# A change to a kernel

A Trainium2 kernel in Tile. Each change is traced through the code before it is run; then its result is given, and at the end why.

## The inputs

From the reference program:

~~~python
D_MODEL = 1024
BATCH = 1
SEQ = 256
DEPTH = 2
GRID_W = 64
Q_BLOCK = 128
HEAD_DIM = 64
ROPE_THETA = 10000.0
EPS = 1e-6
NEG_INF = -1e30
A_HEADS = 8
A_KV_HEADS = 2
B_HEADS = 8
B_BRANCHES = ((128, 1), (512, 4), (2048, 16))
NUM_BUCKETS = 32
REL_MAX_DISTANCE = 1024
C_HEADS = 16
C_Q_RANK = 256
C_KV_RANK = 128
C_NOPE_DIM = 64
C_ROPE_DIM = 32
C_V_DIM = 64
D_FF = 4 * D_MODEL
A_Q_W = A_HEADS * HEAD_DIM
A_KV_W = A_KV_HEADS * HEAD_DIM
B_W = B_HEADS * HEAD_DIM
AB_IN_W = A_Q_W + 2 * A_KV_W + 3 * B_W
AB_OUT_IN = A_Q_W + B_W
C_DOWN_W = C_Q_RANK + C_KV_RANK + C_ROPE_DIM
C_QK_DIM = C_NOPE_DIM + C_ROPE_DIM
C_OUT_IN = C_HEADS * C_V_DIM
N_EVEN = (DEPTH + 1) // 2
N_ODD = DEPTH // 2
kernel_name = "hybrid_gqa_dilated_mla_encoder"
_drawn_inputs = setup_inputs
def setup_inputs(seed: int = 0) -> dict:
    key = jax.random.key(seed)
    ks = jax.random.split(key, 20)
    f32 = jnp.float32
    def w(k, shape, fan_in):
        return jax.random.normal(k, shape, f32) * (fan_in ** -0.5)
    def g(k, shape):
        return 1.0 + 0.02 * jax.random.normal(k, shape, f32)
    return {
        "x": jax.random.normal(ks[0], (BATCH, SEQ, D_MODEL), f32),
        "norm_mix_g": g(ks[1], (DEPTH, D_MODEL)),
        "norm_mlp_g": g(ks[2], (DEPTH, D_MODEL)),
        "ab_w_in": w(ks[3], (N_EVEN, D_MODEL, AB_IN_W), D_MODEL),
        "a_q_norm_g": g(ks[4], (N_EVEN, HEAD_DIM)),
        "a_k_norm_g": g(ks[5], (N_EVEN, HEAD_DIM)),
        "ab_w_out": w(ks[6], (N_EVEN, AB_OUT_IN, D_MODEL), AB_OUT_IN),
        "rel_bias": 0.2 * jax.random.normal(ks[7], (NUM_BUCKETS, B_HEADS), f32),
        "c_w_down": w(ks[8], (N_ODD, D_MODEL, C_DOWN_W), D_MODEL),
        "c_q_norm_g": g(ks[9], (N_ODD, C_Q_RANK)),
        "c_kv_norm_g": g(ks[10], (N_ODD, C_KV_RANK)),
        "c_w_uq": w(ks[11], (N_ODD, C_Q_RANK, C_HEADS * C_QK_DIM), C_Q_RANK),
        "c_w_ukv": w(ks[12], (N_ODD, C_KV_RANK, C_HEADS * (C_NOPE_DIM + C_V_DIM)), C_KV_RANK),
        "c_w_out": w(ks[13], (N_ODD, C_OUT_IN, D_MODEL), C_OUT_IN),
        "mlp_w1": w(ks[14], (DEPTH, D_MODEL, D_FF), D_MODEL),
        "mlp_w2": w(ks[15], (DEPTH, D_FF, D_MODEL), D_FF),
        "final_norm_g": g(ks[16], (D_MODEL,)),
    }
def setup_inputs(seed=0):
    import zlib
    import numpy as np
    out = dict(_drawn_inputs(seed))
    spreads = {}
    factors = {'norm_mix_g': 7.994,
     'a_q_norm_g': 8.0,
     'a_k_norm_g': 8.0,
     'c_q_norm_g': 8.0,
     'c_kv_norm_g': 8.0,
     'final_norm_g': 2.841}
    for name, (base, spread) in spreads.items():
        noise = np.random.default_rng([zlib.crc32(name.encode()), seed]).standard_normal(out[name].shape)
        drawn = base * np.exp(spread * noise) if base else spread * noise
        out[name] = __import__('jax').numpy.asarray(drawn.astype(out[name].dtype))
    for name, factor in factors.items():
        out[name] = (out[name] * factor).astype(out[name].dtype)
    return out
~~~

## The kernel

This version passes the check below.

~~~python
import math
from contextlib import ExitStack
import numpy as np
import concourse.bass as bass
import concourse.tile as tile
from concourse import mybir
from concourse._compat import with_exitstack
F32 = mybir.dt.float32
F32R = mybir.dt.float32r
AF = mybir.ActivationFunctionType
OP = mybir.AluOpType
AX = mybir.AxisListType
PSUM = bass.MemoryType.PSUM
DRAM = bass.MemoryType.DRAM
P = 128
D = 1024
S = 256
NT = S // P
KT = D // P
GRID_W = 64
EPS = 1e-6
NEG = -1e30
HA = 8
HB = 8
HC = 16
DFF = 4096
CW = 2048
BRANCHES = ((128, 1), (512, 4), (2048, 16))
NUM_BUCKETS = 32
REL_MAX_DISTANCE = 1024
G_MIX, G_MLP, G_CQ, G_CKV = 0, 16, 32, 34
N_G = 35
R_AQ, R_AK, R_FIN = 0, 64, 128
N_R = 128 + D
K_COSA, K_SINA, K_CS, K_KR, K_ID, K_FLIP = 0, 128, 256, 512, 768, 896
N_K = 1024
def shape_constants():
    f = np.float32
    def inv_freq(dim):
        return np.power(f(10000.0), -np.arange(0, dim, 2, dtype=f) / f(dim), dtype=f)
    row = np.repeat(np.arange(S // GRID_W, dtype=f), GRID_W)
    col = np.tile(np.arange(GRID_W, dtype=f), S // GRID_W)
    ang = np.concatenate([row[:, None] * inv_freq(32)[None], col[:, None] * inv_freq(32)[None]], 1)
    cosa, sina = np.cos(ang, dtype=f), np.sin(ang, dtype=f)
    cosa = np.concatenate([cosa, cosa], 1)
    sina = np.concatenate([-sina, sina], 1)
    angc = np.arange(S, dtype=f)[:, None] * inv_freq(32)[None]
    cosc, sinc = np.cos(angc, dtype=f), np.sin(angc, dtype=f)
    cosc = np.concatenate([cosc, cosc], 1).T
    sinc = np.concatenate([-sinc, sinc], 1).T
    c = np.zeros((P, N_K), f)
    for t in range(NT):
        rows = slice(t * P, (t + 1) * P)
        c[:, K_COSA + 64 * t:K_COSA + 64 * t + 64] = cosa[rows]
        c[:, K_SINA + 64 * t:K_SINA + 64 * t + 64] = sina[rows]
    c[0:64, K_CS:K_CS + S] = 1.0
    c[64:96, K_CS:K_CS + S] = cosc
    c[96:128, K_CS:K_CS + S] = sinc
    c[:, K_KR:K_KR + S] = np.concatenate([sinc, sinc, cosc, cosc], 0)
    c[:, K_ID:K_ID + P] = np.eye(P, dtype=f)
    c[:, K_FLIP:K_FLIP + P] = np.eye(P, dtype=f)[::-1]
    d = np.arange(-(S - 1), S)
    nb = NUM_BUCKETS // 2
    exact = nb // 2
    n = np.abs(d)
    nf = np.maximum(n, 1).astype(f)
    large = exact + (np.log(nf / f(exact)) / f(math.log(REL_MAX_DISTANCE / exact))
                     * f(nb - exact)).astype(np.int32)
    bucket = np.where(d > 0, nb, 0) + np.where(n < exact, n, np.minimum(large, nb - 1))
    count = np.zeros(d.shape, np.int64)
    for w, dil in BRANCHES:
        count += (n % dil == 0) & (n <= (w // (2 * dil)) * dil)
    oh = np.zeros((NUM_BUCKETS + 1, 2 * S), f)
    oh[bucket, np.arange(len(d))] = 1.0
    oh[NUM_BUCKETS, :len(d)] = np.where(count > 0, np.log(np.maximum(count, 1)), NEG)
    oh[NUM_BUCKETS, len(d):] = NEG
    return c, oh
def weight_chunks():
    order = [("qA", 0), ("qA", 1), ("kvA", 0)]
    order += [("qkB", i) for i in range(4)] + [("vB", 0), ("vB", 1)]
    order += [("outA", i) for i in range(4)]
    for l in range(2):
        if l == 1:
            order += [("down", 0), ("down", 1), ("uq", 0), ("ukv", 0), ("uq", 1)]
            order += [("outC", i) for i in range(4)]
        for u in range(17):
            if u < 16:
                order.append((f"w1_{l}", u))
            if u > 0:
                order.append((f"w2_{l}", u - 1))
    return order
RAW_BUFS, W_BUFS, LEAD = 3, 8, 1
ORDER = weight_chunks()
N_CH = len(ORDER)
def pack_weights(ab_w_in, ab_w_out, c_w_down, c_w_uq, c_w_ukv, c_w_out, mlp_w1, mlp_w2):
    win, wout = ab_w_in[0], ab_w_out[0]
    def kmajor(w):
        r, c = w.shape
        return w.reshape(r // P, P, c).transpose(1, 0, 2).reshape(P, -1)
    perm = np.concatenate([np.arange(64) + 64 * h for j in range(4) for h in (j, j + 4)])
    qa = win[:, :512][:, perm]
    kva, qb, kb, vb = win[:, 512:768], win[:, 768:1280], win[:, 1280:1792], win[:, 1792:2304]
    wout = np.concatenate([wout[:512][perm], wout[512:]], 0)
    kr = c_w_down[0][:, 384:]
    krs = np.concatenate([kr[:, 16:], kr[:, :16]], 1)
    down = np.concatenate([c_w_down[0][:, :384], krs, krs, kr, kr], 1)
    uq = c_w_uq[0].reshape(256, HC, 96)
    uq = np.concatenate([uq, uq[:, :, 80:96], uq[:, :, 64:80]], 2).reshape(256, HC * 128)
    ukv = c_w_ukv[0].reshape(128, HC, 2, 64).transpose(0, 2, 1, 3).reshape(128, 2048)
    out = np.zeros((N_CH, P, CW), np.float32)
    for i, (name, j) in enumerate(ORDER):
        if name == "qA":
            a = kmajor(qa[512 * j:512 * j + 512])
        elif name == "kvA":
            a = kmajor(kva)
        elif name == "qkB":
            half, which = divmod(j, 2)
            a = kmajor((qb, kb)[which][:, 256 * half:256 * half + 256])
        elif name == "vB":
            a = kmajor(vb[512 * j:512 * j + 512])
        elif name in ("outA", "outC"):
            w = wout if name == "outA" else c_w_out[0]
            kh, c = divmod(j, 2)
            a = kmajor(w[512 * kh:512 * kh + 512, 512 * c:512 * c + 512])
        elif name == "down":
            a = kmajor(down[512 * j:512 * j + 512])
        elif name == "uq":
            a = kmajor(uq[:, 1024 * j:1024 * j + 1024])
        elif name == "ukv":
            a = ukv
        elif name.startswith("w1"):
            a = kmajor(mlp_w1[int(name[3])][:, 256 * j:256 * j + 256])
        else:
            a = kmajor(mlp_w2[int(name[3])][256 * j:256 * j + 256])
        out[i] = a
    return out
@with_exitstack
def encoder(ctx: ExitStack, tc: tile.TileContext, x, xt, wall, gcol, grow, const, onehot, relb, out):
    nc = tc.nc
    cp = ctx.enter_context(tc.tile_pool(name="cp", bufs=1))
    wp = ctx.enter_context(tc.tile_pool(name="wp", bufs=1))
    ap = ctx.enter_context(tc.tile_pool(name="ap", bufs=1))
    sp = ctx.enter_context(tc.tile_pool(name="sp", bufs=4))
    ps = ctx.enter_context(tc.tile_pool(name="ps", bufs=1, space=PSUM))
    dp = ctx.enter_context(tc.tile_pool(name="dp", bufs=1, space=DRAM))
    def psum(tag, bufs):
        return ps.tile([P, 512], F32, name=tag, tag=tag, bufs=bufs)
    def mm_bank():
        return psum("mm", 4)
    def s_bank():
        return psum("s", 2)
    def t_bank():
        return psum("pt", 1)
    def o_bank():
        return psum("o", 1)
    def small(n, bufs=4):
        return sp.tile([P, n], F32, name=f"sm{n}", tag=f"sm{n}", bufs=bufs)
    def work():
        return sp.tile([P, 512], F32, name="work", tag="work", bufs=6)
    def halves(z):
        return z.rearrange("p (m t) -> p m t", m=2)
    raws, parts, done = {}, {}, set()
    at = {"take": 0, "piece": 0, "quarter": 0}
    def load(i, pieces=1):
        if i >= N_CH:
            return
        raws[i] = wp.tile([P, CW], F32, name="raw", tag="raw", bufs=RAW_BUFS)
        for q in range(pieces):
            s = slice(q * CW // pieces, (q + 1) * CW // pieces)
            nc.sync.dma_start(raws[i][:, s], wall[i, :, s])
    def split_piece():
        i, q = divmod(at["piece"], 4)
        n = 2 if ORDER[i][0][0] == "w" and ORDER[i][1] > 0 else 1
        at["piece"] += n
        if q % 2 == 0:
            parts[i, q // 2] = [wp.tile([P, CW // 2], F32R, name=z, tag=z, bufs=W_BUFS) for z in ("whi", "wlo")]
        hi, lo = parts[i, q // 2]
        raw = raws[i][:, 512 * q:512 * (q + n)]
        s = slice(512 * (q % 2), 512 * (q % 2 + n))
        nc.scalar.copy(hi[:, s], raw)
        nc.vector.tensor_tensor(lo[:, s], raw, hi[:, s].bitcast(F32), op=OP.subtract)
        if q + n == 4:
            load(i + RAW_BUFS)
    def pump(n=2):
        for _ in range(n):
            p = at["piece"]
            if p >= 4 * N_CH or p >= at["quarter"] + LEAD:
                return
            if p % 4 == 0 and p // 4 >= 4 and p // 4 - 4 not in done:
                return
            split_piece()
    def quarter(n=2):
        at["quarter"] += 1
        pump(n)
    def take(name, j, n, whole=True):
        i = at["take"]
        assert ORDER[i] == (name, j), (ORDER[i], name, j)
        at["take"] += 1
        while whole and at["piece"] < 4 * i + 4:
            split_piece()
        def operand(k, c=slice(None)):
            half, kk = divmod(k, n // 2)
            return tuple(z.rearrange("p (k c) -> p k c", k=n // 2)[:, kk, c] for z in parts[i, half])
        return i, operand
    ALL = slice(None)
    def cols(i, n=P):
        return slice(i * n, i * n + n)
    def mm3(out, a, b, first, last):
        (ah, al), (bh, bl) = a, b
        nc.tensor.matmul(out, ah, bh, start=first, stop=False)
        nc.tensor.matmul(out, ah, bl, start=False, stop=False)
        nc.tensor.matmul(out, al, bh, start=False, stop=last)
    def pair(z, *idx):
        return z[0][idx], z[1][idx]
    def tok(z, k, t):
        return pair(z, ALL, k, cols(t))
    g = cp.tile([P, N_G], F32, name="g")
    nc.sync.dma_start(g, gcol)
    warm = small(1)
    nc.vector.memset(warm, 0.0)
    nc.scalar.activation(warm, warm, AF.Exp)
    xT = ap.tile([P, KT, S], F32, name="xT", tag="OT0")
    xt_v = xt.rearrange("(k p) t -> p k t", p=P)
    def load_x(a, b):
        nc.sync.dma_start(xT[:, a:b], xt_v[:, a:b])
    raws[0] = wp.tile([P, CW], F32, name="raw", tag="raw", bufs=RAW_BUFS)
    for a, b, q in ((0, 1, 0), (1, 2, 1), (2, 4, 2), (4, 8, 4)):
        load_x(a, b)
        for q in range(q, min(b, 4)):
            nc.sync.dma_start(raws[0][:, cols(q, 512)], wall[0, :, cols(q, 512)])
    load(1, 2)
    load(2)
    kc = cp.tile([P, N_K], F32, name="kc")
    xh = cp.tile([P, NT, D], F32, name="xh")
    nc.sync.dma_start(kc, const)
    ident, flip = kc[:, K_ID:K_ID + P], kc[:, K_FLIP:K_FLIP + P]
    junk = cp.tile([P, 512], F32, name="junk")
    mhalf = cp.tile([P, 16], F32, name="mhalf")
    nc.gpsimd.memset(mhalf, -0.5)
    ones = cp.tile([P, P], F32, name="ones")
    nc.gpsimd.memset(ones, 1.0)
    hT = [ap.tile([P, KT, S], F32R, name=f"hT{i}", tag=f"hT{i}") for i in range(2)]
    def rsqrt(u, n, dst):
        y, z = (small(16)[:, :n] for _ in range(2))
        if len(u.shape) == 3:
            y, z, dst = (v.rearrange("p (t h) -> p t h", t=u.shape[1]) for v in (y, z, dst))
            m = mhalf[:, :n].rearrange("p (t h) -> p t h", t=u.shape[1])
        else:
            m = mhalf[:, :n]
        nc.gpsimd.tensor_tensor(y, u, m, op=OP.pow)
        nc.gpsimd.tensor_tensor(z, y, y, op=OP.mult)
        nc.gpsimd.tensor_tensor(z, z, u, op=OP.mult)
        nc.gpsimd.tensor_scalar(z, z, -0.5, 1.5, op0=OP.mult, op1=OP.add)
        nc.gpsimd.tensor_tensor(dst, y, z, op=OP.mult)
    def mean_square(name):
        part, u = small(4), cp.tile([P, NT], F32, name=f"u{name}")
        for t in range(NT):
            for c in range(2):
                nc.scalar.activation(junk, xh[:, t, cols(c, 512)], AF.Square,
                                     accum_out=part[:, 2 * c + t:2 * c + t + 1])
        nc.gpsimd.tensor_tensor(u, part[:, 0:2], part[:, 2:4], op=OP.add)
        nc.gpsimd.tensor_scalar(u, u, 1.0 / D, EPS, op0=OP.mult, op1=OP.add)
        return u
    def row_scales(bank, which, columns):
        for t in range(NT):
            dg = sp.tile([P, P], F32, name="dg", tag="dg", bufs=2)
            nc.vector.tensor_scalar(dg, ident, columns(t), None, op0=OP.mult)
            nc.tensor.matmul(bank[:, which * S + t * P:which * S + t * P + P], ones, dg, start=True, stop=True)
    def attention(heads, fill, dst):
        n = len(heads)
        sb, prob, sums, pts = {}, {}, {}, {}
        def scores(h):
            if h < n:
                sb[h] = s_bank()
                heads[h]["scores"](sb[h])
        def maxima(h):
            if h < n:
                prob[h] = sp.tile([P, NT, S], F32, name="prob", tag="prob", bufs=3)
                sums[h] = small(2)
                heads[h]["max"](h, sb[h], prob[h])
        def exps(h):
            if h < n:
                heads[h]["exp"](h, sb.pop(h), prob[h], sums[h])
        def norm(h):
            if h < n:
                r = small(2)
                nc.vector.reciprocal(r, sums[h])
                for i in range(NT):
                    nc.vector.tensor_scalar(prob[h][:, i], prob[h][:, i], r[:, i:i + 1], None, op0=OP.mult)
        scores(0)
        fill(-1, 0)
        maxima(0)
        exps(0)
        scores(1)
        fill(-1, 1)
        norm(0)
        maxima(1)
        exps(1)
        def values(j):
            ob = o_bank()
            for c in range(NT):
                for s in range(2):
                    nc.tensor.matmul(ob[64 * s:64 * s + 64, :S], heads[2 * j + s]["v"](c), pts[2 * j + s][:, cols(c, S)],
                                     start=c == 0, stop=c == NT - 1)
            nc.scalar.copy(dst[0][:, j], ob[:, :S])
            nc.vector.tensor_tensor(dst[1][:, j], ob[:, :S], dst[0][:, j].bitcast(F32), op=OP.subtract)
        for h in range(n):
            flipped = heads[h]["flip"]
            pt = t_bank()
            for c in range(NT):
                for i in range(NT):
                    q = NT - 1 - i if flipped else i
                    nc.tensor.transpose(pt[:, c * S + q * P:c * S + q * P + P], prob[h][:, i, cols(c)],
                                        flip if flipped else ident)
            pts[h] = sp.tile([P, 512], F32, name="pts", tag="pts", bufs=3)
            nc.scalar.copy(pts[h], pt)
            scores(h + 2)
            norm(h + 1)
            fill(h, 0)
            if h % 2 == 0 and h > 0:
                values(h // 2 - 1)
            maxima(h + 2)
            fill(h, 1)
            exps(h + 2)
        fill(n, 0)
        values(n // 2 - 1)
    def scaled_softmax(scale, nscale):
        nb = {}
        def mx(h, sb, p):
            m, nb[h] = small(2), small(2)
            nc.vector.reduce_max(m, halves(sb), axis=AX.X)
            nc.vector.tensor_tensor(nb[h], m, nscale, op=OP.mult)
        def ex(h, sb, p, l):
            for i in range(NT):
                nc.scalar.activation(p[:, i], sb[:, cols(i, S)], AF.Exp, bias=nb[h][:, i:i + 1],
                                     scale=scale[:, i:i + 1], accum_out=l[:, i:i + 1])
        return {"max": mx, "exp": ex, "flip": False}
    def residual(acc, t, c, scale=None):
        dst = xh[:, t, cols(c, 512)]
        with tc.high_priority():
            if scale is None:
                nc.vector.tensor_tensor(dst, acc, dst, op=OP.add)
            else:
                nc.vector.scalar_tensor_tensor(dst, acc, scale, dst, op0=OP.mult, op1=OP.add)
    def turn(c, t, gbase):
        with tc.high_priority():
            pt = t_bank()
            for q in range(4):
                nc.tensor.transpose(pt[:, cols(q)], xh[:, t, cols(4 * c + q)], ident)
            ks = slice(4 * c, 4 * c + 4)
            gt = work()
            gv, pv = (z.rearrange("p (k t) -> p k t", k=4) for z in (gt, pt))
            nc.vector.tensor_tensor(gv, pv, g[:, gbase + 4 * c:gbase + 4 * c + 4][:, :, None].to_broadcast([P, 4, P]),
                                    op=OP.mult)
            hi, lo = hT[0][:, ks, cols(t)], hT[1][:, ks, cols(t)]
            nc.scalar.copy(hi, gv)
            nc.vector.tensor_tensor(lo, gv, hi.bitcast(F32), op=OP.subtract)
    class Later:
        todo = None
        def put(self, *a):
            self.todo = a
        def flush(self):
            if self.todo is not None:
                turn(*self.todo)
                self.todo = None
    later = Later()
    def out_first(name, src, acc):
        for c in range(2):
            i, w = take(name, c, 4)
            acc[c] = [mm_bank() for _ in range(NT)]
            for k in range(4):
                for t in range(NT):
                    mm3(acc[c][t], tok(src, k, t), w(k), k == 0, False)
                if k == 3:
                    done.add(i)
                quarter()
                yield
    def out_second(name, src, acc, gbase):
        for c in range(2):
            i, w = take(name, 2 + c, 4)
            for t in range(NT):
                for k in range(4):
                    mm3(acc[c][t], tok(src, 4 + k, t), w(k), False, k == 3)
                    if k == 1:
                        quarter()
                        later.flush()
                if t == 1:
                    done.add(i)
                residual(acc[c][t], t, c)
                later.put(c, t, gbase)
                quarter()
    def mlp(l, final, store):
        h2, down_w = {}, {}
        acc = {}
        with tc.tile_pool(name=f"mlp{l}", bufs=3) as mp:
            if final:
                grw = mp.tile([P, D], F32, name="grw", bufs=1)
                nc.gpsimd.dma_start(grw, bass.AP(tensor=grow.tensor, offset=grow.offset + R_FIN,
                                                 ap=[[0, P], [1, D]]))
            def activate(u, banks):
                r = work()
                w = 512 // len(banks)
                for i, b in enumerate(banks):
                    nc.scalar.activation(r[:, cols(i, w)], b[:, :w], AF.Relu)
                nc.vector.tensor_tensor(r, r, r, op=OP.mult)
                hi = mp.tile([P, 2, S], F32R, name="h2h", tag="h2h")
                lo = mp.tile([P, 2, S], F32R, name="h2l", tag="h2l")
                nc.scalar.copy(hi, halves(r))
                nc.vector.tensor_tensor(lo, halves(r), hi.bitcast(F32), op=OP.subtract)
                h2[u] = (hi, lo)
            def rows(out, w, m, ks):
                for k in ks:
                    mm3(out, w(k, cols(m)), pair(hT, ALL, k), k == 0, k == 7)
            def up(u):
                i, w = take(f"w1_{l}", u, 8)
                hb = s_bank()
                for m in range(2):
                    for ks in (range(4), range(4, 8)):
                        rows(hb[:, cols(m, S)], w, m, ks)
                        if m == 1 and ks[0] == 4:
                            done.add(i)
                            activate(u, [hb])
                        quarter()
            def down(u, c, t):
                i, w = down_w[u]
                for k in range(2):
                    mm3(acc[c, t], tok(h2[u], k, t), w(k, cols(c, 512)), u + k == 0,
                        k == 1 and u == (14 if final and c == 1 else 15))
            first = [take(f"w1_{l}", 0, 8)]
            hb = [[s_bank() for _ in range(2)], [mm_bank() for _ in range(2)]]
            for ks in (range(4), range(4, 8)):
                for u in range(2):
                    if len(first) < 2 and u == 1:
                        first.append(take(f"w1_{l}", 1, 8))
                    for m in range(2):
                        rows(hb[u][m][:, :S], first[u][1], m, ks)
                        if m == 1 and ks[0] == 4:
                            done.add(first[u][0])
                            activate(u, hb[u])
                        quarter()
                        later.flush()
            rs2 = cp.tile([P, NT], F32, name=f"rs2{l}")
            nc.vector.reciprocal(rs2, mean_square(f"m{l}"))
            for c in range(2):
                for t in range(NT):
                    acc[c, t] = mm_bank()
            for u in range(2, 16):
                down_w[u - 2] = take(f"w2_{l}", u - 2, 2)
                for c in range(2):
                    for t in range(NT):
                        down(u - 2, c, t)
                        if (c, t) == (1, 1):
                            done.add(down_w[u - 2][0])
                        quarter()
                up(u)
            for u in (14, 15):
                down_w[u] = take(f"w2_{l}", u, 2)
            groups = [(c, t) for c in range(2) for t in range(NT)]
            if not final:
                for c, t in groups:
                    down(14, c, t)
                    quarter()
                    later.flush()
                    down(15, c, t)
                    if (c, t) == (1, 1):
                        done.update(down_w[u][0] for u in (14, 15))
                    residual(acc[c, t], t, c, rs2[:, t:t + 1])
                    later.put(c, t, G_MIX + KT)
                    quarter()
                return
            for t in range(NT):
                y = mp.tile([P, D], F32, name="y", tag="y", bufs=2)
                sq = small(4)
                def add(acc_part, lo, hi, t=t):
                    dst = xh[:, t, lo:hi]
                    nc.vector.scalar_tensor_tensor(dst, acc_part, rs2[:, t:t + 1], dst, op0=OP.mult, op1=OP.add)
                def finish(q, lo, hi, t=t, y=y, sq=sq):
                    nc.scalar.activation(junk[:, :hi - lo], xh[:, t, lo:hi], AF.Square, accum_out=sq[:, q:q + 1])
                    nc.vector.tensor_tensor(y[:, lo:hi], xh[:, t, lo:hi], grw[:, lo:hi], op=OP.mult)
                down(14, 0, t)
                down(15, 0, t)
                add(acc[0, t], 0, 512)
                down(14, 1, t)
                finish(0, 0, 512)
                add(acc[1, t], 512, D)
                for q in range(2):
                    last = s_bank()
                    i, w = down_w[15]
                    lo = 512 + S * q
                    for k in range(2):
                        mm3(last[:, :S], tok(h2[15], k, t), w(k, slice(lo, lo + S)), k == 0, k == 1)
                    add(last[:, :S], lo, lo + S)
                    finish(1 + q, lo, lo + S)
                    if q == 0:
                        u0, u1 = small(1), small(1)
                        nc.vector.tensor_tensor(u0, sq[:, 0:1], sq[:, 1:2], op=OP.add)
                        nc.vector.tensor_scalar(u0, u0, 1.0 / D, EPS, op0=OP.mult, op1=OP.add)
                nc.vector.tensor_scalar(u1, sq[:, 2:3], 1.0 / D, u0, op0=OP.mult, op1=OP.add)
                rf = small(1)
                rsqrt(u1, 1, rf)
                nc.scalar.activation(y[:, :512], y[:, :512], AF.Copy, scale=rf)
                nc.vector.tensor_scalar(y[:, 512:], y[:, 512:], rf, None, op0=OP.mult)
                nc.scalar.dma_start(store[cols(t), :512], y[:, :512])
                nc.sync.dma_start(store[cols(t), 512:], y[:, 512:])
    with tc.tile_pool(name="l0", bufs=1) as lp:
        qA = [lp.tile([P, 4, S], F32R, name=f"qA{s}") for s in range(2)]
        kdA = lp.tile([P, 2, S], F32R, name="kdA")
        klA = lp.tile([P, S], F32R, name="klA")
        vA = lp.tile([P, NT, P], F32, name="vA")
        qB = [lp.tile([P, 4, S], F32R, name=f"qB{s}") for s in range(2)]
        kdB = lp.tile([P, HB, S], F32R, name="kdB")
        klB = lp.tile([P, 4, S], F32R, name="klB")
        vB = lp.tile([P, NT, 512], F32, name="vB")
        tab = lp.tile([P, 4, NT, 64], F32, name="tab")
        rs_b = lp.tile([P, S], F32, name="rs_b")
        fq = lp.tile([P, HA, NT], F32, name="fq")
        nfq = lp.tile([P, HA, NT], F32, name="nfq")
        rs0 = lp.tile([P, NT], F32, name="rs0")
        rq0 = lp.tile([P, NT], F32, name="rq0")
        gaq = lp.tile([P, P], F32, name="gaq")
        rb = lp.tile([NUM_BUCKETS + 1, HB], F32, name="rb")
        OT = [ap.tile([P, KT, S], F32R, name=f"OT{i}", tag=f"OT{i}") for i in range(2)]
        nc.gpsimd.dma_start(gaq, bass.AP(tensor=grow.tensor, offset=grow.offset, ap=[[0, P], [1, P]]))
        oh = sp.tile([P, 512], F32, name="oh", tag="prob", bufs=3)
        nc.gpsimd.dma_start(oh[:NUM_BUCKETS + 1, :], onehot)
        nc.vector.memset(rb, 1.0)
        nc.gpsimd.dma_start(rb[:NUM_BUCKETS, :], relb)
        acc = [mm_bank() for _ in range(NT)]
        with tc.manual_schedule():
            for j in range(2):
                i, w = take("qA", j, 4, whole=False)
                for k in range(4):
                    kk = 4 * j + k
                    gc = g[:, G_MIX + kk:G_MIX + kk + 1]
                    nc.scalar.activation(hT[0][:, kk], xT[:, kk], AF.Copy, scale=gc)
                    nc.vector.scalar_tensor_tensor(hT[1][:, kk], xT[:, kk], gc, hT[0][:, kk].bitcast(F32),
                                                   op0=OP.mult, op1=OP.subtract)
                    split_piece()
                    for t in range(NT):
                        mm3(acc[t], tok(hT, kk, t), w(k), kk == 0, kk == 7)
                    at["quarter"] += 1
                done.add(i)
                if j == 0:
                    nc.sync.dma_start(xh, x.rearrange("(t p) d -> p t d", p=P))
            lines = o_bank()
            nc.tensor.matmul(lines[:HB, :], rb, oh[:NUM_BUCKETS + 1, :], start=True, stop=True)
            line_d = dp.tile([HB, 2 * S], F32, name="line_d")
            ls = sp.tile([P, 512], F32, name="ls", tag="pts", bufs=3)
            nc.scalar.copy(ls[:HB, :], lines[:HB, :])
            nc.gpsimd.dma_start(line_d, ls[:HB, :])
        i, w = take("kvA", 0, 8)
        acckv = [mm_bank() for _ in range(NT)]
        for q in range(4):
            for k in (2 * q, 2 * q + 1):
                for t in range(NT):
                    mm3(acckv[t][:, :S], tok(hT, k, t), w(k), k == 0, k == 7)
            if q == 3:
                done.add(i)
            quarter()
        bias = {}
        def load_bias(j):
            bias[j] = lp.tile([P, 2, 3 * P], F32, name="bias", tag="bias", bufs=2)
            nc.gpsimd.dma_start(bias[j], bass.AP(tensor=line_d.tensor, offset=line_d.offset + 4 * S * j,
                                                 ap=[[1, P], [2 * S, 2], [1, 3 * P]]))
        def rope_a(a, src, heads, i, t):
            b = work()
            v = src.rearrange("p (h e) -> p h e", e=64)
            av, bv = (z[:, :64 * heads].rearrange("p (h e) -> p h e", e=64) for z in (a, b))
            cs, sn = tab[:, i, t], tab[:, i + 1, t]
            nc.vector.tensor_tensor(av, v, cs[:, None, :].to_broadcast([P, heads, 64]), op=OP.mult)
            nc.vector.tensor_tensor(bv[:, :, 0:32], v[:, :, 32:64],
                                    sn[:, None, 0:32].to_broadcast([P, heads, 32]), op=OP.mult)
            nc.vector.tensor_tensor(bv[:, :, 32:64], v[:, :, 0:32],
                                    sn[:, None, 32:64].to_broadcast([P, heads, 32]), op=OP.mult)
            nc.vector.tensor_tensor(a, a, b[:, :64 * heads], op=OP.add)
        def stack(dst, src, col):
            for s in range(2):
                own, other = cols(s, 64), cols(1 - s, 64)
                nc.scalar.copy(dst[s][own, col[0], col[1]], src[own])
                nc.vector.tensor_tensor(dst[s][other, col[0], col[1]], src[own],
                                        dst[s][own, col[0], col[1]].bitcast(F32), op=OP.subtract)
        def mixer_a():
            sums = sp.tile([P, NT, 10], F32, name="sums", tag="sums", bufs=1)
            for t in range(NT):
                sq, sk = work(), work()
                nc.scalar.activation(sq, acc[t], AF.Square)
                nc.scalar.activation(sk[:, :P], acckv[t][:, :P], AF.Square)
                nc.vector.reduce_sum(sums[:, t, 0:8], sq.rearrange("p (h e) -> p h e", e=64), axis=AX.X)
                nc.vector.reduce_sum(sums[:, t, 8:10], sk[:, :P].rearrange("p (h e) -> p h e", e=64), axis=AX.X)
                yield
            for r, (gi, t) in enumerate((a, b) for a in range(2) for b in range(NT)):
                cs, sn = kc[:, K_COSA + 64 * t:K_COSA + 64 * t + 64], kc[:, K_SINA + 64 * t:K_SINA + 64 * t + 64]
                gv = gaq[:, cols(gi, 64)]
                nc.gpsimd.tensor_tensor(tab[:, 2 * gi, t], cs, gv, op=OP.mult)
                nc.gpsimd.tensor_tensor(tab[:, 2 * gi + 1, t, 0:32], sn[:, 0:32], gv[:, 32:64], op=OP.mult)
                nc.gpsimd.tensor_tensor(tab[:, 2 * gi + 1, t, 32:64], sn[:, 32:64], gv[:, 0:32], op=OP.mult)
            u0 = mean_square("a")
            eu = small(2)
            nc.gpsimd.tensor_scalar(eu, u0, EPS, None, op0=OP.mult)
            rsqrt(u0, NT, rs0)
            nc.gpsimd.tensor_scalar(rq0, rs0, 0.125, None, op0=OP.mult)
            rk, f = small(4), sp.tile([P, NT, 8], F32, name="fa", tag="fa", bufs=1)
            for t in range(NT):
                nc.gpsimd.tensor_scalar(sums[:, t], sums[:, t], 1.0 / 64, eu[:, t:t + 1], op0=OP.mult, op1=OP.add)
            rsqrt(sums[:, :, 8:10], 4, rk)
            yield
            for t in range(NT):
                rsqrt(sums[:, t, 0:8], 8, f[:, t])
            nc.gpsimd.tensor_scalar(fq, f.rearrange("p t h -> p h t"), 0.125, None, op0=OP.mult)
            nc.gpsimd.tensor_scalar(nfq, f.rearrange("p t h -> p h t"), -0.125, None, op0=OP.mult)
            yield
            kr = sp.tile([P, NT, P], F32, name="kr", tag="pts", bufs=3)
            for t in range(NT):
                qr = sp.tile([P, 512], F32, name="qr", tag="prob", bufs=3)
                rope_a(qr, acc[t], HA, 0, t)
                pt = t_bank()
                for j in range(4):
                    nc.tensor.transpose(pt[:, cols(j)], qr[:, cols(j)], ident)
                stack(qA, pt.rearrange("p (j q) -> p j q", j=4), (ALL, cols(t)))
                yield
            for t in range(NT):
                rope_a(kr[:, t], acckv[t][:, :P], 2, 2, t)
                for gq in range(2):
                    nc.vector.tensor_scalar(kr[:, t, cols(gq, 64)], kr[:, t, cols(gq, 64)],
                                            rk[:, 2 * t + gq:2 * t + gq + 1], None, op0=OP.mult)
                nc.scalar.activation(vA[:, t], acckv[t][:, P:2 * P], AF.Copy, scale=rs0[:, t:t + 1])
            pk = o_bank()
            for t in range(NT):
                nc.tensor.transpose(pk[:, cols(t)], kr[:, t], ident)
            for s in range(2):
                own, other = cols(s, 64), cols(1 - s, 64)
                nc.scalar.copy(kdA[own, s], pk[own, :S])
                nc.scalar.copy(kdA[other, s], pk[own, :S])
                nc.vector.tensor_tensor(klA[own], pk[own, :S], kdA[own, s].bitcast(F32), op=OP.subtract)
            yield
            rsp = o_bank()
            row_scales(rsp, 0, lambda t: rs0[:, t:t + 1])
            nc.scalar.copy(rs_b, rsp[:, :S])
        def qk_b(half, bank):
            i, w = take("qkB", 2 * half, 8)
            pb = bank()
            q = work()
            for t in range(NT):
                for z in range(2):
                    for k in range(4 * z, 4 * z + 4):
                        mm3(pb[:, cols(t, S)], tok(hT, k, t), w(k), k == 0, k == 7)
                    if t + z == 2:
                        done.add(i)
                    quarter()
                    yield
            i, w = take("qkB", 2 * half + 1, 8)
            kb = bank()
            for m in range(2):
                for z in range(2):
                    for k in range(4 * z, 4 * z + 4):
                        mm3(kb[:, cols(m, S)], w(k, cols(m)), pair(hT, ALL, k), k == 0, k == 7)
                    if m + z == 2:
                        done.add(i)
                    if m == 1 and z == 0:
                        for t in range(NT):
                            nc.scalar.activation(q[:, cols(t, S)], pb[:, cols(t, S)], AF.Copy, scale=rq0[:, t:t + 1])
                    quarter()
                    yield
            pt = bank()
            for m in range(2):
                for t in range(NT):
                    nc.tensor.transpose(pt[:, m * S + t * P:m * S + t * P + P],
                                        q[:, t * S + m * P:t * S + m * P + P], flip)
            two = slice(2 * half, 2 * half + 2)
            stack(qB, halves(pt), (two, ALL))
            kf = work()
            nc.vector.tensor_tensor(halves(kf), halves(kb), rs_b[:, None, :].to_broadcast([P, 2, S]), op=OP.mult)
            for s in range(2):
                own, other = cols(s, 64), cols(1 - s, 64)
                hs = slice(4 * half + s, 4 * half + s + 3, 2)
                nc.scalar.copy(kdB[own, hs], halves(kf[own]))
                nc.scalar.copy(kdB[other, hs], halves(kf[own]))
                nc.vector.tensor_tensor(klB[own, two], halves(kf[own]), kdB[own, hs].bitcast(F32), op=OP.subtract)
            yield
        def v_b():
            va = [mm_bank() for _ in range(NT)]
            for j in range(2):
                i, w = take("vB", j, 4)
                for k in range(4):
                    for t in range(NT):
                        mm3(va[t], tok(hT, 4 * j + k, t), w(k), j + k == 0, j * 4 + k == 7)
                    if k == 3:
                        done.add(i)
                    quarter()
                    yield
            for t in range(NT):
                nc.scalar.activation(vB[:, t], va[t], AF.Copy, scale=rs0[:, t:t + 1])
            yield
        side = mixer_a()
        for _ in qk_b(0, s_bank):
            next(side, None)
        for _ in side:
            pass
        def scores_two(q, kd, kl, s, j, order):
            own = cols(s, 64)
            def f(sb):
                for i in range(NT):
                    o = sb[:, cols(i, S)]
                    nc.tensor.matmul(o, q[s][:, j, cols(order[i])], kd, start=True, stop=False)
                    nc.tensor.matmul(o, q[s][own, j, cols(order[i])], kl, start=False, stop=True)
            return f
        def head_a(h):
            j, s = divmod(h, 2)
            return {"scores": scores_two(qA, kdA[:, s], klA[cols(s, 64)], s, j, (0, 1)),
                    "v": lambda c: vA[:, c, cols(s, 64)],
                    **scaled_softmax(fq[:, 2 * j + s], nfq[:, 2 * j + s])}
        def head_b(h):
            j, s = divmod(h, 2)
            nb = {}
            def mx(n, sb, p):
                m, nb[0] = small(2), small(2)
                for i in range(NT):
                    nc.vector.tensor_tensor_reduce(
                        out=p[:, i], in0=sb[:, cols(i, S)], in1=bias[j][:, s, i * P:i * P + S],
                        op0=OP.add, op1=OP.max, scale=1.0, scalar=-3.0e38, accum_out=m[:, i:i + 1])
                nc.vector.tensor_scalar(nb[0], m, -1.0, None, op0=OP.mult)
                if s == 1 and j < 2:
                    load_bias(j + 2)
            def ex(n, sb, p, l):
                for i in range(NT):
                    nc.scalar.activation(p[:, i], p[:, i], AF.Exp, bias=nb[0][:, i:i + 1],
                                         accum_out=l[:, i:i + 1])
            return {"scores": scores_two(qB, kdB[:, h], klB[cols(s, 64), j], s, j, (1, 0)), "max": mx, "exp": ex,
                    "v": lambda c: vB[:, c, cols(h, 64)], "flip": True}
        oacc = {}
        for j in range(2):
            load_bias(j)
        def filler():
            yield from qk_b(1, mm_bank)
            yield from v_b()
            yield "second"
            yield from out_first("outA", OT, oacc)
        fl = filler()
        phase = [0]
        def fill(h, part):
            if phase[0] == 0:
                n = 1 if h < 7 else 100
            else:
                n = 1 if part == 0 or h >= 14 else 0
            if h < 0:
                n = 1
            for _ in range(n):
                r = next(fl, None)
                if r == "second":
                    phase[0] = 1
                    return
                if r is None and n == 100:
                    return
        attention([head_a(h) for h in range(HA)] + [head_b(h) for h in range(HB)], fill, OT)
        for _ in fl:
            pass
    out_second("outA", OT, oacc, G_MLP)
    mlp(0, False, None)
    with tc.tile_pool(name="l1", bufs=1) as lp:
        cqT = [lp.tile([P, 2, S], F32R, name=f"cqT{i}") for i in range(2)]
        ckT = [lp.tile([P, S], F32R, name=f"ckT{i}") for i in range(2)]
        qT = lp.tile([P, HC, S], F32, name="qT")
        kT = lp.tile([P, HC, S], F32, name="kT")
        vC = lp.tile([P, NT, D], F32, name="vC")
        kra = lp.tile([P, S], F32, name="kra")
        both = lp.tile([P, 2 * NT], F32, name="both")
        sc, nsc = both[:, :NT], both[:, NT:]
        OT = [ap.tile([P, KT, S], F32R, name=f"OT{i}", tag=f"OT{i}") for i in range(2)]
        M_CK, M_CQ0, M_CQ1, M_KR = 2, 0, 1, 3
        pd = {M_CK: s_bank(), M_CQ0: s_bank(), M_CQ1: mm_bank(), M_KR: mm_bank()}
        order = (M_CK, M_CQ0, M_CQ1, M_KR)
        sqs = sp.tile([P, 2, S], F32, name="sqs", tag="prob", bufs=3)
        ckg = sp.tile([P, 2, S], F32, name="ckg", tag="prob", bufs=3)
        def after_down(m):
            v = pd[m][:, :S]
            if m == M_KR:
                nc.scalar.copy(kra, v)
            elif m == M_CK:
                nc.scalar.activation(ckg[:, 0], v, AF.Copy, scale=g[:, G_CKV:G_CKV + 1])
                nc.scalar.activation(ckg[:, 1], v, AF.Square)
            else:
                gc = g[:, G_CQ + m:G_CQ + m + 1]
                nc.scalar.activation(cqT[0][:, m], v, AF.Copy, scale=gc)
                nc.vector.scalar_tensor_tensor(cqT[1][:, m], v, gc, cqT[0][:, m].bitcast(F32),
                                               op0=OP.mult, op1=OP.subtract)
                nc.scalar.activation(sqs[:, m], v, AF.Square)
        for j in range(2):
            i, w = take("down", j, 4)
            for n, m in enumerate(order):
                for k in range(4):
                    kk = 4 * j + k
                    mm3(pd[m][:, :S], w(k, cols(m)), pair(hT, ALL, kk), kk == 0, kk == 7)
                if n == 3:
                    done.add(i)
                if j == 1:
                    after_down(m)
                quarter()
                later.flush()
        def latent():
            u1 = mean_square("c")
            yield
            pm = o_bank()
            for t in range(NT):
                nc.tensor.matmul(pm[:, t:t + 1], ckg[:, 1, cols(t)], ones[:, 0:1], start=True, stop=True)
                for k in range(2):
                    nc.tensor.matmul(pm[:, 2 + t:3 + t], sqs[:, k, cols(t)], ones[:, 0:1], start=k == 0, stop=k == 1)
            uu, eu, f = small(6), small(2), small(6)
            nc.gpsimd.tensor_scalar(eu, u1, EPS, None, op0=OP.mult)
            nc.vector.scalar_tensor_tensor(uu[:, 0:2], pm[:, 0:2], 1.0 / 128, eu, op0=OP.mult, op1=OP.add)
            nc.vector.scalar_tensor_tensor(uu[:, 2:4], pm[:, 2:4], 1.0 / 256, eu, op0=OP.mult, op1=OP.add)
            nc.gpsimd.tensor_copy(uu[:, 4:6], u1)
            rsqrt(uu, 6, f)
            yield
            nc.gpsimd.tensor_scalar(sc, f[:, 2:4], 96.0 ** -0.5, None, op0=OP.mult)
            nc.gpsimd.tensor_scalar(nsc, f[:, 2:4], -(96.0 ** -0.5), None, op0=OP.mult)
            pr = t_bank()
            row_scales(pr, 0, lambda t: f[:, t:t + 1])
            ckf = work()
            nc.vector.tensor_tensor(ckf[:, :S], ckg[:, 0], pr[:, :S], op=OP.mult)
            nc.scalar.copy(ckT[0], ckf[:, :S])
            nc.vector.tensor_tensor(ckT[1], ckf[:, :S], ckT[0].bitcast(F32), op=OP.subtract)
            yield
            row_scales(pr, 1, lambda t: f[:, 4 + t:5 + t])
            tr, krb = work(), work()
            nc.vector.tensor_tensor(tr[:, :S], kc[:, K_KR:K_KR + S], pr[:, S:], op=OP.mult)
            nc.vector.tensor_tensor(krb[64:128, :S], kra[0:64], tr[0:64, :S], op=OP.mult)
            nc.vector.tensor_tensor(kra[64:128], kra[64:128], tr[64:128, :S], op=OP.mult)
            nc.vector.tensor_tensor(kra[64:128], kra[64:128], krb[64:128, :S], op=OP.add)
            yield
        def q_up(j):
            i, w = take("uq", j, 2)
            for hp in range(4):
                pb = mm_bank()
                for m in range(2):
                    for k in range(2):
                        mm3(pb[:, cols(m, S)], w(k, cols(2 * hp + m)), pair(cqT, ALL, k), k == 0, k == 1)
                if hp == 3:
                    done.add(i)
                quarter()
                h = 8 * j + 2 * hp
                nc.vector.tensor_tensor(qT[:, h:h + 2], halves(pb),
                                        kc[:, None, K_CS:K_CS + S].to_broadcast([P, 2, S]), op=OP.mult)
                yield
        side = latent()
        for _ in q_up(0):
            next(side, None)
        for _ in side:
            pass
        iv, wv = take("ukv", 0, 2)
        def k_up(q):
            pb = mm_bank()
            for m in range(2):
                mm3(pb[:, cols(m, S)], wv(0, cols(2 * q + m)), ckT, True, True)
            nc.vector.tensor_copy(kT[64:128, 4 * q:4 * q + 4],
                                  kra[64:128][:, None, :].to_broadcast([64, 4, S]))
            pv = halves(pb)
            nc.scalar.copy(kT[0:64, 4 * q:4 * q + 3:2], pv[0:64])
            nc.scalar.copy(kT[0:64, 4 * q + 1:4 * q + 4:2], pv[64:128])
        k_up(0)
        quarter(1)
        for c in range(2):
            for t in range(NT):
                pb = mm_bank()
                mm3(pb, pair(ckT, ALL, cols(t)), wv(1, cols(c, 512)), True, True)
                nc.scalar.copy(vC[:, t, cols(c, 512)], pb)
            quarter(1)
        oacc = {}
        def filler():
            up = q_up(1)
            k_up(1)
            yield
            k_up(2)
            yield
            next(up)
            yield
            k_up(3)
            done.add(iv)
            quarter()
            yield
            for _ in up:
                yield
            yield "second"
            yield from out_first("outC", OT, oacc)
        fl = filler()
        phase = [0]
        def fill(h, part):
            if h < 0 or part == 1:
                n = 0
            else:
                n = 1 if phase[0] == 0 or h >= 8 else 0
            for _ in range(n):
                if next(fl, None) == "second":
                    phase[0] = 1
        def head_c(h):
            def scores(sb):
                for i in range(NT):
                    nc.tensor.matmul(sb[:, cols(i, S)], qT[:, h, cols(i)], kT[:, h], start=True, stop=True)
            return {"scores": scores, "v": lambda c: vC[:, c, cols(h, 64)], **soft}
        soft = scaled_softmax(sc, nsc)
        attention([head_c(h) for h in range(HC)], fill, OT)
        for _ in fl:
            pass
    out_second("outC", OT, oacc, G_MLP + KT)
    mlp(1, True, out)
def kernel(x, norm_mix_g, norm_mlp_g, ab_w_in, a_q_norm_g, a_k_norm_g, ab_w_out, rel_bias, c_w_down,
           c_q_norm_g, c_kv_norm_g, c_w_uq, c_w_ukv, c_w_out, mlp_w1, mlp_w2, final_norm_g):
    import concourse.bacc as bacc
    from concourse.bass_utils import run_bass_kernel_spmd
    a = {k: np.asarray(v) for k, v in locals().items() if k not in ("bacc", "run_bass_kernel_spmd")}
    const, onehot = shape_constants()
    def column(v):
        return v.reshape(-1, P).T
    arrays = {
        "x": np.ascontiguousarray(a["x"][0]),
        "xt": np.ascontiguousarray(a["x"][0].T),
        "wall": pack_weights(a["ab_w_in"], a["ab_w_out"], a["c_w_down"], a["c_w_uq"], a["c_w_ukv"],
                             a["c_w_out"], a["mlp_w1"], a["mlp_w2"]),
        "gcol": np.ascontiguousarray(np.concatenate(
            [column(a["norm_mix_g"]), column(a["norm_mlp_g"]), column(a["c_q_norm_g"]),
             column(a["c_kv_norm_g"])], 1)),
        "grow": np.concatenate([a["a_q_norm_g"][0], a["a_k_norm_g"][0], a["final_norm_g"]])[None],
        "const": const,
        "onehot": onehot,
        "relb": np.ascontiguousarray(a["rel_bias"]),
    }
    nc = bacc.Bacc("TRN2", target_bir_lowering=False, num_devices=1)
    args = [nc.dram_tensor(f"in_{k}", v.shape, mybir.dt.from_np(v.dtype), kind="ExternalInput").ap()
            for k, v in arrays.items()]
    out = nc.dram_tensor("out_0", (S, D), F32, kind="ExternalOutput").ap()
    with tile.TileContext(nc) as tc:
        encoder(tc, *args, out)
    r = run_bass_kernel_spmd(nc, [{f"in_{k}": v for k, v in arrays.items()}], core_ids=[0])
    return r.results[0]["out_0"].reshape(1, S, D)
~~~

## The check

Each version is built for the chip and then run in the instruction-level simulator with its race detector on. The run must end, and the outputs must be finite and agree with the reference within bounds. A version can fail by a data race, a semaphore race, a deadlock, NaN or inf, wrong values, a read of memory that it has not written, or a refusal by the build. The simulator fills memory that was never written with NaN and refuses most reads of bytes that still belong to an earlier tile. Tile gives a tile its slot at its first write; tiles of one tag take their slots in the order in which the code first writes them, while other ready work may be reordered; a deadlock over slots is found when the kernel is built.

## Change 1, to the kernel above

~~~diff
--- before.py
+++ after.py
@@ -89,7 +89,7 @@
             if u > 0:
                 order.append((f"w2_{l}", u - 1))
     return order
-RAW_BUFS, W_BUFS, LEAD = 3, 8, 1
+RAW_BUFS, W_BUFS, LEAD, EARLY = 3, 8, 2, 2
 ORDER = weight_chunks()
 N_CH = len(ORDER)
 def pack_weights(ab_w_in, ab_w_out, c_w_down, c_w_uq, c_w_ukv, c_w_out, mlp_w1, mlp_w2):
@@ -477,12 +477,12 @@
                 def finish(q, lo, hi, t=t, y=y, sq=sq):
                     nc.scalar.activation(junk[:, :hi - lo], xh[:, t, lo:hi], AF.Square, accum_out=sq[:, q:q + 1])
                     nc.vector.tensor_tensor(y[:, lo:hi], xh[:, t, lo:hi], grw[:, lo:hi], op=OP.mult)
+                down(14, 1, t)
+                add(acc[1, t], 512, D)
                 down(14, 0, t)
                 down(15, 0, t)
                 add(acc[0, t], 0, 512)
-                down(14, 1, t)
                 finish(0, 0, 512)
-                add(acc[1, t], 512, D)
                 for q in range(2):
                     last = s_bank()
                     i, w = down_w[15]
@@ -603,13 +603,13 @@
             for t in range(NT):
                 nc.gpsimd.tensor_scalar(sums[:, t], sums[:, t], 1.0 / 64, eu[:, t:t + 1], op0=OP.mult, op1=OP.add)
             rsqrt(sums[:, :, 8:10], 4, rk)
+            keys.append(rk)
             yield
             for t in range(NT):
                 rsqrt(sums[:, t, 0:8], 8, f[:, t])
             nc.gpsimd.tensor_scalar(fq, f.rearrange("p t h -> p h t"), 0.125, None, op0=OP.mult)
             nc.gpsimd.tensor_scalar(nfq, f.rearrange("p t h -> p h t"), -0.125, None, op0=OP.mult)
             yield
-            kr = sp.tile([P, NT, P], F32, name="kr", tag="pts", bufs=3)
             for t in range(NT):
                 qr = sp.tile([P, 512], F32, name="qr", tag="prob", bufs=3)
                 rope_a(qr, acc[t], HA, 0, t)
@@ -618,6 +618,8 @@
                     nc.tensor.transpose(pt[:, cols(j)], qr[:, cols(j)], ident)
                 stack(qA, pt.rearrange("p (j q) -> p j q", j=4), (ALL, cols(t)))
                 yield
+        def mixer_a_keys(rk):
+            kr = sp.tile([P, NT, P], F32, name="kr", tag="pts", bufs=3)
             for t in range(NT):
                 rope_a(kr[:, t], acckv[t][:, :P], 2, 2, t)
                 for gq in range(2):
@@ -691,11 +693,6 @@
             for t in range(NT):
                 nc.scalar.activation(vB[:, t], va[t], AF.Copy, scale=rs0[:, t:t + 1])
             yield
-        side = mixer_a()
-        for _ in qk_b(0, s_bank):
-            next(side, None)
-        for _ in side:
-            pass
         def scores_two(q, kd, kl, s, j, order):
             own = cols(s, 64)
             def f(sb):
@@ -751,6 +748,16 @@
                     return
                 if r is None and n == 100:
                     return
+        keys = []
+        side = mixer_a()
+        for _ in qk_b(0, s_bank):
+            next(side, None)
+        for _ in range(EARLY):
+            next(fl)
+        for _ in side:
+            pass
+        for _ in mixer_a_keys(keys[0]):
+            pass
         attention([head_a(h) for h in range(HA)] + [head_b(h) for h in range(HB)], fill, OT)
         for _ in fl:
             pass
~~~

### Trace

1. Hunks in order.
 - Constants: `LEAD` goes 1 to 2, and `EARLY` = 2 is new. This touches split timing, tags `raw`, `whi`, `wlo`.
 - Final MLP: `down(14, 1, t)` and `add(acc[1, t], 512, D)` move ahead of the c=0 group (mm banks, `xh`).
 - `mixer_a`: `keys.append(rk)` is added, and `kr` leaves (tag `pts`).
 - `def mixer_a_keys(rk)` now opens before the second t loop, so every line from there to `def qk_b` belongs to it: `kr`, `vA`, `pk`, `kdA`, `klA`, a `yield`, `rsp`, `rs_b`.
 - The old driver loop goes. A new one sits after `fill`: `qk_b(0)` interleaved with `mixer_a`, two `next(fl)`, the rest of `side`, then `mixer_a_keys(keys[0])`.

2. Does `LEAD` 2 overrun the weight slots? Each chunk takes two halves of `whi`, so 8 bufs hold 4 chunks. `pump` still returns on `p // 4 - 4 not in done`, so chunk 7 cannot be split by it before chunk 3's last reader is written. Example: after kvA's first quarter, `at["quarter"]` is 9 and piece is 12, and 12 >= 11 returns. In the MLP a split advances 2 pieces from an even q, so q + n never passes 4. `load(i + 3)` still follows the last read of raw i. The guard line closes this.

3. Final MLP, t=0. acc[1,0] receives u=0..13, then `down(14, 1, t)` with stop true at u == 14, then the add reads it into `xh[:, t, 512:1024]`. Later the `last` banks add u=15 into 512..767 and 768..1023 before `finish(1 + q, ...)`. `finish(0, 0, 512)` follows the add of 0..512. Both 512-wide sums are complete before their squares. The two groups use different banks, so neither start flag clears the other. Numbers are the same up to rounding.

4. Names: `keys = []` runs before the first `next(side)`, so the closure finds it. `rk` comes from `small(4)`, tag sm4 with 4 bufs; between its write and its reads in `mixer_a_keys`, no further `small(4)` is written, since `rsqrt` uses sm16. It survives.

5. The early filler: its first segment does `pb = mm_bank()`, the fifth mm tile, after acc[0], acc[1], acckv[0], acckv[1]. It needs acc[0]'s slot. Is acc[0]'s last read already written? `mixer_a` now yields at t=0, t=1, after `rk`, after `nfq`, after qr t=0 and after qr t=1: six yields, ended by a seventh next. `qk_b(0)` yields 4 + 4 + 1 = 9 times, so all of `rope_a(qr, acc[t], ...)` precedes the filler. In tag `mm` only pb is allocated in two segments; `kb` comes with the fifth. No slot cycle appears.

6. Who writes each tile `qk_b(0)` reads? In segment 7 (m=1, z=0) it reads `rq0`, written during the third next of `side`; fine. After its eighth yield, segment 9 runs `nc.vector.tensor_tensor(halves(kf), halves(kb), rs_b[:, None, :]...)`. The sole writer of `rs_b` is `nc.scalar.copy(rs_b, rsp[:, :S])`.
 - Before the change, `mixer_a` had yields 1 to 6 as above and 7 after `klA`, and its eighth next ran `row_scales` and the copy, immediately before segment 9.
 - After the change, that copy is the tail of `mixer_a_keys`, which is first iterated only after the whole `for _ in qk_b(0, s_bank)` loop and the two `next(fl)`.

7. Could anything else fill `rs_b` first? It is `lp.tile([P, S], F32, name="rs_b")` in a bufs=1 pool, with no memset. In segment 9 it has no write in program order, so no dependency exists to delay the read; the later copy merely becomes a write after that read. Tile derives dependencies from traced order, so it cannot turn this into write-then-read. `kf` then feeds `kdB` and `klB` for heads B 0..3. The read is of a tile never written, on every schedule.

8. Remaining: `kr` under tag `pts` (3 bufs) follows `ls`, its reader already issued; operands and engines of the moved lines are unchanged. `qk_b(1)` reaches its `rs_b` read in its ninth segment, inside attention, after the copy, so only half 0 is hit.

9. Weighing: one certain fault, the read of `rs_b` in `qk_b(0)` ahead of its only write. The unwritten tile would hold NaN if the read were let through, and the NaN would flow into the B keys, but the read itself comes first. The forecast is a read of never-written memory, with NaN as the less likely label.

Verdict before the run: it reads memory that it has not written, or goes out of bounds (chance of passing: 3 in 100).

### Result

The version read memory that it had not written, or went out of bounds.

~~~text
RuntimeError: Attempt to read data for sbuf tensor rs_b_116 (id: 30) accessed memory that's uninitialized
~~~

## Trying a fix

Step 6 found this: `rs_b_116` is the `rs_b` tile that `qk_b(0)` reads in segment 9, while its writer became the tail of `mixer_a_keys`. A repair must write it within the first eight nexts of `side`; the end of `mixer_a` does so and keeps the keys late.

~~~diff
--- before.py
+++ after.py
@@ -619,4 +619,7 @@
                 stack(qA, pt.rearrange("p (j q) -> p j q", j=4), (ALL, cols(t)))
                 yield
+            rsp = o_bank()
+            row_scales(rsp, 0, lambda t: rs0[:, t:t + 1])
+            nc.scalar.copy(rs_b, rsp[:, :S])
         def mixer_a_keys(rk):
             kr = sp.tile([P, NT, P], F32, name="kr", tag="pts", bufs=3)
@@ -636,7 +639,4 @@
                 nc.vector.tensor_tensor(klA[own], pk[own, :S], kdA[own, s].bitcast(F32), op=OP.subtract)
             yield
-            rsp = o_bank()
-            row_scales(rsp, 0, lambda t: rs0[:, t:t + 1])
-            nc.scalar.copy(rs_b, rsp[:, :S])
         def qk_b(half, bank):
             i, w = take("qkB", 2 * half, 8)
~~~

The seventh next of `side` now writes `rs_b`, two segments ahead of the read in segment 9, and `rs0` is written by the third. In tag `o`, `rsp` now comes before `pk`; its one reader is written first, so the single slot frees without a cycle. In tag `mm` the early filler still takes only the slot of `acc[0]`, already read. A second fault hidden by the first, through `LEAD` or the moved keys, remains the smaller risk. Chance of passing: 91 in 100.

The patched version passed the check.

The run confirms that the patched version passes in the simulator; it was not run on a chip. The patch cures the fault and gives up only the postponement of the `rs_b` lines. No run tested `LEAD`, `EARLY` or the moved sums alone. "A repair must write it within the first eight nexts of `side`" is too strict: `qk_b(0)` could write it itself at the start of segment 9, as `rs0` is ready by then.

## Why change 1 failed

The rule comes from the message: a VectorE multiply's read of an SBUF tile that nothing has written is refused. Before the change the eighth `next(side, None)` issued the copy into the tile just before segment 9 of `qk_b(0)`, which protected the multiply.

A chip would be harmed too, though that is not run. By the code, leftover bytes would scale the B keys of heads 0 to 3 in `kdB` and `klB`.

The trace in hindsight. Step 6 decided it by counting the yields of `qk_b(0)`, and step 7 closed the escape routes. The recounts hold: nine yields in `qk_b(0)`, six left in `mixer_a`, the old copy on the eighth next, `pb` as the fifth mm tile, and 12 >= 11 in step 2.

Step 2 is false in "In the MLP a split advances 2 pieces from an even q". `split_piece` needs `ORDER[i][1] > 0`, so the index 0 chunks of `w1_` and `w2_` advance by 1. The conclusion stands.

The pass of the patched version supports the conclusions of steps 2 to 5 in the simulator: `LEAD` 2, the reordered final sums, `rk` and the early filler remain in it.

To carry over. When a generator interleaved with another is split and part of it runs later, list every tile the postponed part writes and count yields to check that each write is still issued before the other generator's first read.
